# A change to a kernel

A Trainium2 kernel in Tile. Each change is traced through the code before it is run; then its result is given, and at the end why.

## The inputs

From the reference program:

~~~python
D_MODEL = 1024
BATCH = 1
SEQ = 512
DEPTH = 2
EPS = 1e-6
D_FF = 2816
CONV_WIDTH = 4
D_RG = D_MODEL // 2
RG_BLOCKS = 8
RG_C = 8.0
ML_HEADS = 4
D_ML = D_MODEL // 2
ML_HEAD_DIM = D_ML // ML_HEADS
ML_CHUNK = 128
D_AB_IN = 2 * D_RG + 4 * D_ML + 2 * ML_HEADS
NSA_HEADS = 16
NSA_GROUPS = 4
NSA_HEAD_DIM = 64
NSA_KV = NSA_GROUPS * NSA_HEAD_DIM
NSA_WIDTH = NSA_HEADS * NSA_HEAD_DIM
CMP_BLOCK = 32
CMP_STRIDE = 16
CMP_HIDDEN = 256
SEL_BLOCK = 64
SEL_TOPN = 8
WINDOW = 256
NSA_QBLOCK = 64
NSA_BRANCHES = 3
D_NSA_IN = NSA_WIDTH + 6 * NSA_KV + NSA_BRANCHES * NSA_HEADS
FORCED_SCORE = 1e6
N_EVEN = (DEPTH + 1) // 2
N_ODD = DEPTH // 2
kernel_name = "hybrid_rglru_mlstm_nsa_macaron"
~~~

The reference program's inputs, by name, type and shape:

~~~text
x: float32 [1, 512, 1024]
ffn1_norm: float32 [2, 1024]
ffn1_w_gu: float32 [2, 1024, 5632]
ffn1_w_down: float32 [2, 2816, 1024]
mix_norm: float32 [2, 1024]
ffn2_norm: float32 [2, 1024]
ffn2_w_gu: float32 [2, 1024, 5632]
ffn2_w_down: float32 [2, 2816, 1024]
ab_w_in: float32 [1, 1024, 3080]
rg_conv_w: float32 [1, 4, 512]
rg_conv_b: float32 [1, 512]
rg_w_r: float32 [1, 8, 64, 64]
rg_b_r: float32 [1, 512]
rg_w_i: float32 [1, 8, 64, 64]
rg_b_i: float32 [1, 512]
rg_lambda: float32 [1, 512]
ml_conv_w: float32 [1, 4, 1024]
ml_conv_b: float32 [1, 1024]
ml_b_i: float32 [1, 4]
ml_b_f: float32 [1, 4]
ml_norm: float32 [1, 512]
ab_w_out: float32 [1, 1024, 1024]
nsa_w_in: float32 [1, 1024, 2608]
nsa_pe_k: float32 [1, 32, 64]
nsa_k_w1: float32 [1, 2048, 256]
nsa_k_b1: float32 [1, 256]
nsa_k_w2: float32 [1, 256, 64]
nsa_pe_v: float32 [1, 32, 64]
nsa_v_w1: float32 [1, 2048, 256]
nsa_v_b1: float32 [1, 256]
nsa_v_w2: float32 [1, 256, 64]
nsa_b_gate: float32 [1, 48]
nsa_w_out: float32 [1, 1024, 1024]
final_norm: float32 [1024]
~~~

## The kernel

This version passes the check below. Parts that the changes do not touch are left out, as marked.

~~~python
import math
from contextlib import ExitStack
import concourse.bass as bass
import concourse.tile as tile
from concourse import mybir
F32 = mybir.dt.float32
F32R = mybir.dt.float32r
AF = mybir.ActivationFunctionType
OP = mybir.AluOpType
P = 128
T = 512
NT = T // P
D = 1024
KT = D // P
DFF = 2816
JT = DFF // P
# ... lines 17 to 24 stand in the diff
PRM = {}
def _prm_columns():
    n = 0
    for name, w in (
        ("ffn1_norm0", 8), ("ffn1_norm1", 8), ("mix_norm0", 8), ("mix_norm1", 8),
        ("ffn2_norm0", 8), ("ffn2_norm1", 8), ("final_norm", 8),
        ("rg_conv_w", 16), ("rg_conv_b", 4), ("rg_b_r", 4), ("rg_b_i", 4),
        ("ml_conv_w", 32), ("ml_conv_b", 8), ("ml_norm", 4), ("ml_b_i", 1), ("ml_b_f", 1),
        ("k_b1", 2), ("v_b1", 2), ("pe_k", 16), ("pe_v", 16), ("b_gate", 1),
    ):
        PRM[name] = n
# ... lines 36 to 42 stand in the diff
        bp = ctx.enter_context(tc.tile_pool(name="bp", bufs=1))
        wp = ctx.enter_context(tc.tile_pool(name="wp", bufs=3))
        tp = ctx.enter_context(tc.tile_pool(name="tp", bufs=2))
        pp = ctx.enter_context(tc.tile_pool(name="pp", bufs=8, space=bass.MemoryType.PSUM))
        X = [cp.tile([P, T], F32, name=f"X{i}", tag=f"X{i}") for i in range(KT)]
        prm = cp.tile([P, NPRM], F32, name="prm")
        ones = cp.tile([P, 2], F32, name="ones")
        ident = cp.tile([P, P], F32, name="ident")
# ... lines 51 to 60 stand in the diff
            c = PRM[name] + i
            return prm[:rows, c:c + 1]
        def psum():
            return pp.tile([P, T], F32, name="ps", bufs=PSB)
# ... lines 65 to 70 stand in the diff
        nc.gpsimd.affine_select(out=ident, in_=ident, compare_op=OP.not_equal, fill=1.0,
                                base=0, pattern=[[-1, P]], channel_multiplier=1)
        def operand(b):
            x = slots((b, b + 1, b + 2, b + 3), F32R, "x")
            return x[:8], x[8:]
        def prep(i, g, x, sq=True):
            gc = col(g, i)
            xh, xl = x[0][i], x[1][i]
            nc.scalar.activation(xh, X[i], AF.Copy, scale=gc)
            nc.vector.scalar_tensor_tensor(xl, X[i], gc, xh.bitcast(F32), op0=OP.mult, op1=OP.subtract)
            if sq:
                square(i)
        def square(i, add=True):
            if i == 0:
                nc.scalar.activation(acc, X[i], AF.Square)
            else:
                sq = tp.tile([P, T], F32, name="t2", bufs=3)
                nc.scalar.activation(sq, X[i], AF.Square)
# ... lines 89 to 94 stand in the diff
        def rsqrt(dst, ms, root):
            t = tp.tile([P, 16], F32, name="rt")[:, :ms.shape[1]]
            nc.vector.reciprocal(dst, root)
            nc.vector.scalar_tensor_tensor(t, dst, -0.5, dst, op0=OP.mult, op1=OP.mult)
            nc.vector.tensor_mul(t, t, ms)
            nc.vector.scalar_tensor_tensor(dst, t, 1.5, dst, op0=OP.add, op1=OP.mult)
        def rms_sum(parts):
            ps = psum()
            for t in range(NT):
                for n, s in enumerate(parts):
                    nc.tensor.matmul(ps[:, 2 * t:2 * t + 2], s[:, t * P:(t + 1) * P], ones,
                                     start=n == 0, stop=n == len(parts) - 1)
            ms = tp.tile([P, NT], F32, name="ms")
            root = tp.tile([P, NT], F32, name="root")
# ... lines 109 to 114 stand in the diff
                nc.tensor.matmul(ps[:, t * P:(t + 1) * P], Rcol[:, t:t + 1].to_broadcast([P, P]), ident,
                                 start=True, stop=True)
            nc.scalar.activation(R, ps, AF.Copy)
            return ps
        def rms():
            rms_sum([acc])
            rms_row()
        def wraw(src, n=CW):
            raw = wp.tile([P, CW], F32, name="raw", bufs=2)
            nc.sync.dma_start(raw[:, :n], src)
            return raw
        def wload(src, n=CW, eng=None):
            with tc.high_priority(offset=AHEAD):
                raw = wraw(src, n)
                hi = wp.tile([P, CW], F32R, name="whi")
                lo = wp.tile([P, CW], F32R, name="wlo")
# ... lines 131 to 140 stand in the diff
            for k in range(KT):
                mm3(ps, hi[:, k * P:(k + 1) * P], lo[:, k * P:(k + 1) * P], x[0][k], x[1][k],
                    k == 0, k == KT - 1)
            return ps
        early = {}
        def ahead(x, name, ids):
            with tc.manual_schedule(engines=PE_ONLY):
                for i in ids:
                    if i == ids[-1]:
                        rms_sum([acc])
                    early[name, i] = proj(a[name][i], x)
                rms_row()
        def proj_steps(src, x, eng, got):
            hi, lo = wload(src, eng=eng)
            ps = psum()
            for k in range(KT):
                mm3(ps, hi[:, k * P:(k + 1) * P], lo[:, k * P:(k + 1) * P], x[0][k], x[1][k],
                    k == 0, k == KT - 1)
# ... lines 159 to 161 left out
            for _ in got[0]:
                pass
            got[0] = got[1](ps)
            yield
        def fm(x, name, i, eng=None, ps=None):
            return early.pop((name, i), None) or proj(a[name][i], x, eng, ps)
        def proj_tok(src, x):
            pss = [psum() for _ in range(NT)]
            for c in range(KT // 2):
                hi, lo = wload(src[c])
                for kk in range(2):
                    k = 2 * c + kk
                    wh, wl = hi[:, kk * T:(kk + 1) * T], lo[:, kk * T:(kk + 1) * T]
                    for t in range(NT):
                        xh = x[0][k][:, t * P:(t + 1) * P]
                        xl = x[1][k][:, t * P:(t + 1) * P]
                        nc.tensor.matmul(pss[t], xh, wh, start=k == 0, stop=False)
# ... lines 179 to 189 stand in the diff
                nc.vector.tensor_mul(t1, pg, R)
# ... lines 191 to 244 stand in the diff
            QT, KTr, SO = (blk(b, F32, n)[:, :4 * T] for b, n in ((8, "qT"), (9, "kT"), (10, "so")))
            V1, NUM = (blk(b, F32, n).rearrange("p (c h e) -> p c h e", c=NT, h=NH)
                       for b, n in ((11, "v1"), (12, "num")))
            hs = slots((13,), F32, "hs")
            misc = blk(14, F32, "misc")
            EP, KQ = slots((15,), F32, "ep"), slots((16,), F32, "kq")
            qT = QT.rearrange("p (h t) -> p h t", h=NH)
            kT = KTr.rearrange("p (h t) -> p h t", h=NH)
            sig_o = SO.rearrange("p (h t) -> p h t", h=NH)
            C = misc[:, :NH * 129].rearrange("p (h e) -> p h e", h=NH)
            h4 = lambda s: s.rearrange("p (h t) -> p h t", h=NH)
            mask = cp.tile([P, P], F32, name="mlmask")
            nc.gpsimd.memset(mask, 0.0)
            nc.gpsimd.affine_select(out=mask, in_=mask, compare_op=OP.is_ge, fill=BIG,
                                    base=0, pattern=[[1, P]], channel_multiplier=-1)
            sel = [ident[0:4, h:h + 1].to_broadcast([4, P]) for h in range(NH)]
            sp = cp.tile([P, 4], F32, name="sp")
            w1 = cp.tile([P, 4], F32, name="spw1")
# ... lines 263 to 290 left out
                y = tp.tile([P, T], F32, name="t2", bufs=3)
                conv(ps, "rg_conv_w", i, 4, "rg_conv_b", rg[i % 2], y)
            def rg_gate(i):
                xc, r, gx = rg[i % 2], rg[2 + i % 2], rg[4 + i]
                for wi, bias, dst in ((0, "rg_b_r", r), (1, "rg_b_i", gx)):
                    pg = psum2()
# ... lines 297 to 343 left out
                y = tp.tile([P, T], F32, name="t2", bufs=3)
                dst = qT[:, i] if i < 4 else kT[:, i - 4]
                conv(ps, "ml_conv_w", i, 8, "ml_conv_b", dst, y)
                z = tp.tile([P, T], F32, name="t1", bufs=3)
# ... lines 348 to 351 left out
                z = tp.tile([P, T], F32, name="t1", bufs=3)
# ... lines 353 to 357 left out
                z = tp.tile([P, T], F32, name="t1", bufs=3)
# ... lines 359 to 392 left out
                    Dt = h4(tp.tile([P, T], F32, name="t2", bufs=3))
# ... lines 394 to 422 left out
            YB = [blk(b, F32R, n)[:, :4 * T].rearrange("p (h t) -> p h t", h=NH) for b, n in ((6, "ybh"), (7, "ybl"))]
# ... lines 424 to 432 left out
            for c in range(NT):
                nc.scalar.activation(sqr[:, c], hn[:, c], AF.Square)
            nc.vector.tensor_reduce(ss, sqr, axis=mybir.AxisListType.X, op=OP.add)
            nc.vector.tensor_scalar(ss, ss, 1.0 / 128, EPS, op0=OP.mult, op1=OP.add)
            root = tp.tile([P, 16], F32, name="root16")
            nc.scalar.activation(root, ss.rearrange("p c h -> p (c h)"), AF.Sqrt)
            rsqrt(fac.rearrange("p c h -> p (c h)"), ss.rearrange("p c h -> p (c h)"), root)
            for i in range(4):
                rg_out(i)
            roots(yah[3].bitcast(F32))
            for c in range(NT):
                cs = slice(c * P, (c + 1) * P)
                nc.vector.tensor_mul(hn[:, c], hn[:, c], fac[:, c].unsqueeze(2).to_broadcast([P, NH, P]))
                py = psum2()
                for h in range(NH):
                    nc.tensor.transpose(h4(py)[:, h], hn[:, c, h], ident)
                z = h4(tp.tile([P, T], F32, name="t2", bufs=3))
                nc.vector.tensor_mul(z, h4(py), sig_o[:, :, cs])
# ... lines 451 to 458 stand in the diff
            KH = slots((4,), F32R, "kh")
            b5, b6, b7 = (blk(b, F32R, f"k{b}") for b in (5, 6, 7))
            KL = [b5[:, m * T:(m + 1) * T] for m in range(2)]
            VC = b5[:, 2 * T:3 * T].rearrange("p (g e) -> p g e", g=NG)
            kw = [t[:, n * 576:(n + 1) * 576] for t in (b6, b7) for n in range(3)]
            KWH, KWL = kw[0:4], kw[4:6]
            V = [t[:, n * 1024:(n + 1) * 1024].rearrange("p (b g e) -> p b g e", b=2, g=NG)
                 for t in (blk(b, F32R, f"v{b}") for b in (8, 9)) for n in range(2)]
            PB = [blk(b, F32, f"pb{b}") for b in (14, 15, 16)]
# ... lines 468 to 471 left out
            gate = PB[0][:, 1792:1984].rearrange("p (t c) -> p t c", t=NT)
            MC = PB[1][:, 1792:1920].rearrange("p (t n) -> p t n", t=NT)
# ... lines 474 to 478 left out
            nc.gpsimd.affine_select(out=masks[:, 4 * P:], in_=masks[:, 4 * P:], compare_op=OP.is_ge, fill=BIG,
                                    base=0, pattern=[[-1, P]], channel_multiplier=1)
            nc.gpsimd.affine_select(out=masks[:, 0:P], in_=masks[:, 0:P], compare_op=OP.is_ge, fill=BIG,
                                    base=-1, pattern=[[1, P]], channel_multiplier=-1)
# ... lines 483 to 485 left out
            nc.gpsimd.affine_select(out=MC, in_=MC, compare_op=OP.is_ge, fill=BIG,
                                    base=-31, pattern=[[P, NT], [-16, 32]], channel_multiplier=1)
            nc.gpsimd.memset(valid0, 1.0)
            nc.gpsimd.affine_select(out=valid0, in_=valid0, compare_op=OP.is_ge, fill=0.0,
                                    base=-31, pattern=[[0, 2]], channel_multiplier=1)
# ... lines 491 to 499 left out
            def cmp_hidden(kv, w1, pe, b1):
# ... lines 501 to 506 left out
                p2 = [psum2(), psum2()]
# ... lines 508 to 557 left out
                y = tp.tile([P, T], F32, name="t1", bufs=3)
# ... lines 559 to 568 left out
            def values():
                pss = proj_tok(a["nsa_v"], x)
                for t in range(NT):
                    pv = pss[t].rearrange("p (b g e) -> p b g e", b=2, g=NG)
                    nc.scalar.activation(V[t][:, :, :, 0:H2], pv, AF.Copy, scale=Rcol[:, t:t + 1])
                    nc.vector.scalar_tensor_tensor(V[t][:, :, :, H2:P], pv, Rcol[:, t:t + 1],
                                                   V[t][:, :, :, 0:H2].bitcast(F32), op0=OP.mult, op1=OP.subtract)
            def gates():
                ps = proj(a["nsa_fm"][8], x)
                gz = tp.tile([P, T], F32, name="t1", bufs=3)
# ... lines 579 to 593 left out
                y = tp.tile([P, T], F32, name="t1", bufs=3)
# ... lines 595 to 621 left out
            def scores(u):
# ... lines 623 to 656 left out
                def last():
# ... lines 658 to 670 left out
            def outputs(u):
                g, qb, par = u
# ... lines 673 to 675 left out
                blocks = [(1, V[k][:, 0, g], k * P) for k in range(qb + 1)]
                blocks += [(2, V[k][:, 1, g], (k - kb0) * P) for k in range(kb0, qb + 1)]
                pairs = [blocks[n:n + 2] for n in range(0, len(blocks), 2)] + [[(0, VC[0:32, g], 0)]]
                parts, po = {}, []
                def turn(n):
                    pair = pairs[n]
                    kk = 32 if pair[0][0] == 0 else P
# ... lines 683 to 688 left out
                    ph = tp.tile([P, T], F32, name="t1", bufs=3).bitcast(F32R)
                    pl = tp.tile([P, T], F32, name="t2", bufs=3).bitcast(F32R)
# ... lines 691 to 695 left out
                def add(n):
                    if n == 0:
                        po.append(psum2())
                    kk, ph, pl = parts.pop(n)
                    for m, (_, v, _) in enumerate(pairs[n]):
                        ms = slice(m * 2 * P, (m + 1) * 2 * P)
                        nc.tensor.matmul(po[0][:, :2 * P], v, ph[:kk, ms], start=n == 0 and m == 0, stop=False)
                        nc.tensor.matmul(po[0][:, :2 * P], v, pl[:kk, ms], start=False,
                                         stop=n == len(pairs) - 1 and m == len(pairs[n]) - 1)
                    if n < len(pairs) - 1:
                        return
                    if g not in OB:
                        OB[g] = blk((12, 13, 0, 1)[g], F32R, f"o{g}")[:, :4 * T].rearrange("p (k t) -> p k t", k=4)
                    if par == 0:
                        sums[0] = tp.tile([P, 2 * P], F32, name="o", bufs=1)
                    o, own, oth = sums[0], half[par], half[1 - par]
                    nc.scalar.activation(o[own], po[0][oth, :2 * P], AF.Copy)
                    nc.vector.tensor_add(o[own], po[0][own, :2 * P], o[own])
                    if par == 1:
                        oh, ol = OB[g][:, 0:2, qs], OB[g][:, 2:4, qs]
                        o = o.rearrange("p (k t) -> p k t", k=2)
                        nc.vector.tensor_copy(oh, o)
# ... lines 718 to 726 stand in the diff
                        mm3(ps, hi[:, k * P:(k + 1) * P], lo[:, k * P:(k + 1) * P], ob[:, k % 2], ob[:, 2 + k % 2],
# ... lines 728 to 735 stand in the diff
                    cmp_in(kv, m)
            hk, hv = cmp_hidden(0, "k_w1", "pe_k", "k_b1"), cmp_hidden(1, "v_w1", "pe_v", "v_b1")
            for f in (lambda: keys(0, 0), lambda: keys(1, 0), values, gates):
                next(hk)
                f()
# ... lines 741 to 747 left out
            def fillers():
                got = [iter(()), None]
                for f, n, m in ((query_parts, 11, (2,)), (query_parts, 12, (3,)), (key_parts, 5, (0, 1)),
                                (key_parts, 7, (1, 1)), (query_parts, 13, (4,)), (query_parts, 14, (5,)),
                                (query_parts, 15, (6,)), (query_parts, 16, (7,))):
                    got[1] = lambda ps, f=f, m=m: f(*m, ps)
                    yield from proj_steps(a["nsa_fm"][n], x, nc.gpsimd, got)
# ... lines 755 to 761 stand in the diff
                    left[0] -= 1
                    next(work, None)
                elif left[1]:
                    left[1] -= 1
                    next(more)
            with tc.manual_schedule(engines=PE_ONLY):
# ... lines 768 to 772 left out
                for n, u in enumerate(units):
                    ou = outputs(u)
                    sc = scores(units[n + 2]) if n + 2 < len(units) else []
                    end, rest = (17, left[0]) if n < 17 else (len(units), left[1])
                    fl = [fill] * -(-rest // (end - n))
# ... lines 778 to 781 left out
                    at = 0
                    for k, (turn, add) in enumerate(ou):
                        turn()
                        to = -(-len(items) * (k + 1) // len(ou))
                        for f in items[at:to]:
                            f()
                        at = to
                        late.append(add)
                        if len(late) > 1:
                            late.pop(0)()
                for f in late:
                    f()
                while left[1]:
                    fill()
# ... lines 796 to 809 stand in the diff
                nc.tensor.matmul(ps[:, :P], ident, ident, start=True, stop=True)
        w0 = [tuple(wp.tile([P, CW], dt, name=nm, bufs=b) for nm, dt, b in
                    (("raw", F32, 2), ("whi", F32R, None), ("wlo", F32R, None))) for _ in range(2)]
        src = a["wgu"][0][0]
        cuts = (0, 1, 4, 8)
        def piece(n):
            cs = slice(cuts[n] * P, cuts[n + 1] * P)
            for w in range(2):
                raw, hi, lo = w0[w]
                nc.sync.dma_start(raw[:, cs], src[w][:, cs])
                nc.scalar.activation(hi[:, cs], raw[:, cs], AF.Copy)
                (nc.gpsimd if n and w else nc.vector).tensor_sub(lo[:, cs], raw[:, cs], hi[:, cs].bitcast(F32))
# ... lines 822 to 865 stand in the diff
    f = np.float32
    r = {}
    r["xT"] = v["x"][0].T.reshape(KT, P, T).transpose(1, 0, 2)
    def mtiles(w):
# ... lines 870 to 876 left out
    for n in range(2):
        for nm in ("ffn1", "ffn2"):
            gus.append(mtiles(v[nm + "_w_gu"][n]).reshape(2, JT, P, D).transpose(1, 0, 2, 3))
            wds.append(mtiles(v[nm + "_w_down"][n]))
    r["wgu"], r["wd"] = np.stack(gus), np.stack(wds)
# ... lines 882 to 889 left out
    r["ab_out"] = mtiles(v["ab_w_out"][0])
    gates = np.zeros((P, 8, P), f)
    for wi, nm in enumerate(("rg_w_r", "rg_w_i")):
        for b in range(8):
            lo = 64 * (b % 2)
# ... lines 895 to 900 left out
    r["nsa_out"] = mtiles(v["nsa_w_out"][0])
# ... lines 902 to 906 left out
    prm = np.zeros((P, NPRM), f)
    def put(name, cols):
        cols = np.asarray(cols)
        prm[:cols.shape[0], PRM[name]:PRM[name] + cols.shape[1]] = cols
# ... lines 911 to 941 left out
~~~

## The check

Each version is built for the chip and then run in the instruction-level simulator with its race detector on. The run must end, and the outputs must be finite and agree with the reference within bounds. A version can fail by a data race, a semaphore race, a deadlock, NaN or inf, wrong values, a read of memory that it has not written, or a refusal by the build. The simulator fills memory that was never written with NaN and refuses most reads of bytes that still belong to an earlier tile. Tile gives a tile its slot at its first write; tiles of one tag take their slots in the order in which the code first writes them, while other ready work may be reordered; a deadlock over slots is found when the kernel is built.

## Change 1, to the kernel above

~~~diff
--- before.py
+++ after.py
@@ -17,8 +17,11 @@
 EPS = 1e-6
 BIG = 1e30
 CW = 1024
-BW = 4 * 516
+BW = {11: 4 * 516, 12: 4 * 516, 14: 4 * 516}
 AHEAD = 90
+SAHEAD = 230
+EV = 320
+H = T // 2
 PSB = 5
 NCMP = 31
 PE_ONLY = {mybir.EngineType.PE}
@@ -36,7 +39,7 @@
         n += w
     return n
 NPRM = _prm_columns()
-def build(tc, a, out, stages=("f0a", "ab", "f0b", "f1a", "nsa", "f1b")):
+def build(tc, a, out):
     nc = tc.nc
     with ExitStack() as ctx:
         cp = ctx.enter_context(tc.tile_pool(name="cp", bufs=1))
@@ -51,10 +54,11 @@
         eps = cp.tile([P, 1], F32, name="eps")
         warm = cp.tile([P, 1], F32, name="warm")
         acc = cp.tile([P, T], F32, name="acc")
+        ng = cp.tile([P, 48], F32, name="ng")
         R = cp.tile([P, T], F32, name="R")
         Rcol = cp.tile([P, NT], F32, name="Rcol")
         def blk(i, dt, name):
-            return bp.tile([P, BW], dt, name=name, tag=f"b{i}")
+            return bp.tile([P, BW.get(i, 4 * T)], dt, name=name, tag=f"b{i}")
         def slots(blocks, dt, name):
             return [t[:, s * T:(s + 1) * T] for t in (blk(b, dt, f"{name}{b}") for b in blocks) for s in range(4)]
         def col(name, i=0, rows=P):
@@ -65,6 +69,7 @@
         def psum2():
             return pp.tile([P, T], F32, name="pt", bufs=8 - PSB)
         nc.scalar.dma_start(prm, a["prm"])
+        nc.scalar.activation(ng, prm[:, 0:48], AF.Copy, scale=-1.0)
         nc.vector.memset(ones, 1.0)
         nc.vector.memset(eps, EPS)
         nc.gpsimd.memset(ident, 0.0)
@@ -89,6 +94,16 @@
                 if add:
                     nc.gpsimd.tensor_add(acc, acc, sq)
                 return sq
+        def square_half(i, t):
+            ts = slice(t * H, (t + 1) * H)
+            if i == 0:
+                nc.scalar.activation(acc[:, ts], X[i][:, ts], AF.Square)
+                return None
+            sq = tp.tile([P, T], F32, name="t2", bufs=3)[:, :H]
+            nc.scalar.activation(sq, X[i][:, ts], AF.Square)
+            if i < KT - 1:
+                nc.gpsimd.tensor_add(acc[:, ts], acc[:, ts], sq)
+            return sq
         def roots(after):
             nc.scalar.activation(warm, after[:, 0:1], AF.Sqrt, scale=0.0, bias=eps)
         roots(eps)
@@ -109,6 +124,25 @@
             nc.scalar.activation(root, ps[:, 0:2 * NT:2], AF.Sqrt, scale=1.0 / D, bias=eps)
             nc.vector.tensor_scalar(ms, ps[:, 0:2 * NT:2], 1.0 / D, EPS, op0=OP.mult, op1=OP.add)
             rsqrt(Rcol, ms, root)
+        def rms_sum_half(t, sq):
+            ps = psum()
+            for c in range(2):
+                n = 2 * t + c
+                nc.tensor.matmul(ps[:, 2 * c:2 * c + 2], acc[:, n * P:(n + 1) * P], ones, start=True, stop=False)
+                nc.tensor.matmul(ps[:, 2 * c:2 * c + 2], sq[:, c * P:(c + 1) * P], ones, start=False, stop=True)
+            ms = tp.tile([P, NT], F32, name="ms")[:, :2]
+            root = tp.tile([P, NT], F32, name="root")[:, :2]
+            nc.scalar.activation(root, ps[:, 0:4:2], AF.Sqrt, scale=1.0 / D, bias=eps)
+            nc.vector.tensor_scalar(ms, ps[:, 0:4:2], 1.0 / D, EPS, op0=OP.mult, op1=OP.add)
+            rsqrt(Rcol[:, 2 * t:2 * t + 2], ms, root)
+        def rms_row_half(t):
+            ps = psum2()
+            for c in range(2):
+                n = 2 * t + c
+                nc.tensor.matmul(ps[:, c * P:(c + 1) * P], Rcol[:, n:n + 1].to_broadcast([P, P]), ident,
+                                 start=True, stop=True)
+            nc.scalar.activation(R[:, t * H:(t + 1) * H], ps[:, :H], AF.Copy)
+            return ps[:, :H]
         def rms_row():
             ps = psum2()
             for t in range(NT):
@@ -131,10 +165,10 @@
                 nc.scalar.activation(hi[:, :n], raw[:, :n], AF.Copy)
                 (eng or nc.vector).tensor_sub(lo[:, :n], raw[:, :n], hi[:, :n].bitcast(F32))
             return hi, lo
-        def mm3(ps, wh, wl, xh, xl, start, stop):
-            nc.tensor.matmul(ps, wh, xh, start=start, stop=False)
-            nc.tensor.matmul(ps, wh, xl, start=False, stop=False)
-            nc.tensor.matmul(ps, wl, xh, start=False, stop=stop)
+        def mm3(ps, wh, wl, xh, xl, start, stop, on=False):
+            nc.tensor.matmul(ps, wh, xh, start=start, stop=False, skip_group_check=on)
+            nc.tensor.matmul(ps, wh, xl, start=False, stop=False, skip_group_check=on)
+            nc.tensor.matmul(ps, wl, xh, start=False, stop=stop, skip_group_check=on)
         def proj(src, x, eng=None, ps=None):
             hi, lo = wload(src, eng=eng)
             ps = ps or psum()
@@ -179,11 +213,179 @@
                         nc.tensor.matmul(pss[t], xl, wh, start=False, stop=False)
                         nc.tensor.matmul(pss[t], xh, wl, start=False, stop=k == KT - 1)
             return pss
-        def ffn(wgu, wd, x, hb, nxt, first=None):
-            hs = slots(hb, F32R, "h")
-            HH, HL = hs[0::2], hs[1::2]
-            at = 19 if first else 15
-            wait = []
+        QS = ("B11", "Q7", "Q6", "B21", "Q4", "Q5", "B22")
+        class Quarters:
+            halves = True
+            def __init__(self, gname, qb, fb):
+                self.g, self.qb, self.fb = gname, qb, fb
+                self.Q, self.sq = {}, {}
+                f1, f2 = (blk(b, F32, f"qf{b}")[:, :4 * T].rearrange("p (s k t) -> p s k t", s=2, k=4)
+                          for b in fb[:2])
+                self.xg, self.d7, self.b11, self.b21 = f1[:, 0], f1[:, 1], f2[:, 0], f2[:, 1]
+            def tile(self, i, t):
+                self.sq[t] = square_half(i, t)
+                if t:
+                    self.early(i)
+            def early(self, i):
+                g, n = col(self.g, i), ng[:, PRM[self.g] + i:PRM[self.g] + i + 1]
+                if i < 4:
+                    nc.scalar.activation(self.xg[:, i], X[i][:, H:], AF.Copy, scale=g)
+                else:
+                    nc.vector.scalar_tensor_tensor(self.d7[:, i - 4], X[i][:, H:], n, self.xg[:, i - 4],
+                                                   op0=OP.mult, op1=OP.add)
+            def split(self, name, src, parts=1):
+                t = blk(self.qb[QS.index(name)], F32R, f"q{name}")
+                hi, lo = (t[:, n * 4 * H:(n + 1) * 4 * H].rearrange("p (k t) -> p k t", k=4) for n in range(2))
+                for n in range(parts):
+                    ks = slice(n * 4 // parts, (n + 1) * 4 // parts)
+                    nc.scalar.activation(hi[:, ks], src[:, ks], AF.Copy)
+                    nc.vector.tensor_sub(lo[:, ks], src[:, ks], hi[:, ks].bitcast(F32))
+                self.Q[name] = hi, lo
+            def first(self):
+                for i in range(KT):
+                    n = ng[:, PRM[self.g] + i:PRM[self.g] + i + 1]
+                    nc.vector.scalar_tensor_tensor((self.b11, self.b21)[i // 4][:, i % 4], X[i][:, :H], n, R[:, :H],
+                                                   op0=OP.mult, op1=OP.mult)
+                    if i == 3:
+                        self.split("B11", self.b11)
+            def mid(self):
+                with tc.high_priority(offset=60):
+                    rms_sum_half(0, self.sq[0])
+                    rms_row_half(0)
+                    self.first()
+                    self.split("B21", self.b21)
+            def second(self, row, parts):
+                f3 = blk(self.fb[2], F32, "qf3")[:, :4 * T].rearrange("p (s k t) -> p s k t", s=2, k=4)
+                q6, q4 = f3[:, 0], f3[:, 1]
+                for n in range(parts):
+                    ks = slice(n * 4 // parts, (n + 1) * 4 // parts)
+                    nc.vector.tensor_mul(self.d7[:, ks], self.d7[:, ks],
+                                         row.unsqueeze(1).to_broadcast([P, 4 // parts, H]))
+                nc.gpsimd.tensor_mul(self.xg, self.xg, R[:, H:].unsqueeze(1).to_broadcast([P, 4, H]))
+                self.split("Q7", self.d7, parts)
+                nc.vector.scalar_tensor_tensor(q6, self.b11, -1.0, self.d7, op0=OP.mult, op1=OP.subtract)
+                self.split("Q6", q6)
+                nc.gpsimd.tensor_add(self.b11, self.xg, self.b11)
+                nc.vector.scalar_tensor_tensor(q4, self.b21, -1.0, q6, op0=OP.mult, op1=OP.subtract)
+                self.split("Q4", q4)
+                nc.gpsimd.tensor_sub(self.xg, self.d7, self.xg)
+                self.split("Q5", self.b11)
+                self.split("B22", self.xg)
+        class Rows:
+            halves = False
+            def __init__(self, gname, base):
+                self.g, self.x = gname, operand(base)
+            def tile(self, i, t):
+                prep(i, self.g, self.x)
+        def closing(prod, upd, fin):
+            for t in range(2 if fin.halves else 1):
+                ts = slice(t * H, (t + 1) * H) if fin.halves else slice(0, T)
+                for i in range(KT):
+                    ps = psum()[:, :ts.stop - ts.start]
+                    prod(i, ps, ts)
+                    upd(i, ps, ts)
+                    fin.tile(i, t)
+                    if t and i == 2:
+                        fin.mid()
+        turns = [0, 0]
+        def parts(m):
+            at = turns[0] % 5
+            turns[0] += 1
+            if at < 3:
+                return wp.tile([P, CW], F32R, name="whi"), wp.tile([P, CW], F32R, name="wlo")
+            t = blk(parts.blocks[at - 3], F32R, f"wx{at}")
+            return t[:, :CW], t[:, CW:2 * CW]
+        def quartered(w, rb):
+            ra, rc = (blk(rb[2 * (turns[1] % 2) + i], F32, f"r{i}")[:, :4 * T].rearrange("p (s c) -> p s c", s=4)
+                      for i in range(2))
+            turns[1] += 1
+            nc.sync.dma_start(ra[:, 0:4:3], w[0].rearrange("p (s c) -> p s c", s=2))
+            nc.sync.dma_start(rc[:, 3], w[1][:, :T])
+            nc.sync.dma_start(rc[:, 0], w[1][:, T:])
+            nc.gpsimd.tensor_add(ra[:, 1], ra[:, 0], rc[:, 3])
+            nc.gpsimd.tensor_add(rc[:, 1], rc[:, 0], rc[:, 3])
+            nc.gpsimd.tensor_add(ra[:, 2], ra[:, 0], rc[:, 1])
+            nc.gpsimd.tensor_add(rc[:, 2], ra[:, 3], ra[:, 2])
+            return {"B11": ra[:, 0:1], "Q7": ra[:, 1:2], "Q6": ra[:, 2:3], "B21": ra[:, 3:4], "Q4": rc[:, 0:1],
+                    "Q5": rc[:, 1:2], "B22": rc[:, 2:3], ("B11", "Q7"): ra[:, 0:2], ("Q6", "B21"): ra[:, 2:4],
+                    ("Q7", "Q6"): ra[:, 1:3], ("Q4", "Q5"): rc[:, 0:2]}
+        def into(jobs):
+            hi, lo = parts(len(jobs))
+            at = 0
+            for W, src, names in jobs:
+                cs = slice(at * T, (at + len(names)) * T)
+                src = src.rearrange("p s c -> p (s c)")
+                nc.scalar.activation(hi[:, cs], src, AF.Copy)
+                nc.vector.tensor_sub(lo[:, cs], src, hi[:, cs].bitcast(F32))
+                for name in names:
+                    W[name] = hi[:, at * T:(at + 1) * T], lo[:, at * T:(at + 1) * T]
+                    at += 1
+        class Pair:
+            def __init__(self, Q, down):
+                self.Q, self.down, self.W = Q, down, {}
+            def load(self, w, rb):
+                with tc.high_priority(offset=SAHEAD):
+                    q = quartered(w, rb)
+                    for names in (("B11", "Q7"), ("Q6", "B21"), ("Q4", "Q5"), ("B22",)):
+                        if names[0] not in self.W and names[-1] not in self.W:
+                            into([(self.W, q[names if len(names) > 1 else names[0]], names)])
+                return self
+            def product(self, ps, name, start):
+                wh, wl = self.W[name]
+                xh, xl = self.Q[name]
+                for k in range(4):
+                    ks = slice(k * P, (k + 1) * P)
+                    mm3(ps[:, :H], wh[:, ks], wl[:, ks], xh[:, k], xl[:, k], start and k == 0, k == 3, not start)
+            def p1(self):
+                self.a, self.t1 = psum(), tp.tile([P, T], F32, name="t1", bufs=3)
+                self.product(self.a, "B11", True)
+                with tc.high_priority(offset=EV):
+                    nc.scalar.activation(self.t1[:, :H], self.a[:, :H], AF.Copy)
+            def p2(self):
+                b = psum()
+                self.product(b, "B21", True)
+                with tc.high_priority(offset=EV):
+                    nc.vector.tensor_add(self.t1[:, :H], b[:, :H], self.t1[:, :H])
+                nc.scalar.activation(self.t1[:, :H], self.t1[:, :H], AF.Silu, scale=-1.0)
+            def p7(self):
+                self.e, self.t2 = psum2(), tp.tile([P, T], F32, name="t2", bufs=3)
+                self.product(self.e, "Q7", True)
+                with tc.high_priority(offset=EV):
+                    nc.scalar.activation(self.t2[:, H:], self.e[:, :H], AF.Copy)
+            def p6(self):
+                self.product(self.a, "Q6", False)
+                with tc.high_priority(offset=EV):
+                    nc.scalar.activation(self.t2[:, :H], self.a[:, :H], AF.Copy)
+            def p4(self):
+                self.product(self.e, "Q4", False)
+                with tc.high_priority(offset=EV):
+                    nc.vector.tensor_add(self.t2[:, :H], self.e[:, :H], self.t2[:, :H])
+            def p5(self):
+                self.product(self.a, "Q5", False)
+                with tc.high_priority(offset=EV):
+                    nc.vector.tensor_add(self.t2[:, H:], self.a[:, :H], self.t2[:, H:])
+            def p3(self):
+                self.product(self.a, "B22", False)
+                with tc.high_priority(offset=EV):
+                    nc.scalar.activation(self.t1[:, H:], self.a[:, :H], AF.Silu, scale=-1.0)
+                with tc.high_priority(offset=EV // 2):
+                    nc.vector.tensor_mul(self.t2, self.t1, self.t2)
+                    self.down(self.t2)
+        def ffn(wgu, wd, x, quarters, lay, fin, first=None):
+            hb, rb, parts.blocks = lay
+            NH = 2 * len(hb)
+            H4 = {}
+            def hpart(j):
+                b = hb[j % NH // 2]
+                if b not in H4:
+                    H4[b] = slots((b,), F32R, "h")
+                return H4[b][2 * (j % 2):2 * (j % 2) + 2]
+            def downs(j):
+                def down(t2):
+                    hh, hl = hpart(j)
+                    nc.scalar.activation(hh, t2, AF.Copy)
+                    nc.vector.tensor_sub(hl, t2, hh.bitcast(F32))
+                return down
             def hidden(j, pg, pu):
                 t1 = tp.tile([P, T], F32, name="t1", bufs=3)
                 t2 = tp.tile([P, T], F32, name="t2", bufs=3)
@@ -191,54 +393,123 @@
                 nc.scalar.activation(t1, t1, AF.Silu)
                 nc.vector.tensor_mul(t2, pu, R)
                 nc.vector.tensor_mul(t2, t1, t2)
-                hh, hl = HH[j], HL[j]
-                nc.scalar.activation(hh, t2, AF.Copy)
-                nc.vector.tensor_sub(hl, t2, hh.bitcast(F32))
-            for j in range(JT):
-                (gh, gl), (uh, ul) = first if first and j == 0 else (wload(wgu[j, 0]), wload(wgu[j, 1]))
-                pg, pu = psum(), psum2()
-                seq = [(k, w) for k in range(KT) for w in range(2)]
-                if j:
-                    seq.sort(key=lambda e: e[1])
-                with tc.manual_schedule(engines=PE_ONLY) if j < 2 else ExitStack():
-                    for n, (k, w) in enumerate(seq):
-                        ks = slice(k * P, (k + 1) * P)
-                        ps, hi, lo = ((pg, gh, gl), (pu, uh, ul))[w]
-                        mm3(ps, hi[:, ks], lo[:, ks], x[0][k], x[1][k], k == 0, k == KT - 1)
-                        if 16 * j + n == at:
-                            rms_sum([acc])
-                        if 16 * j + n == at + 5:
-                            rms_row()
-                wait.append((j, pg, pu))
-                if 16 * j + 15 < at + 5:
-                    continue
-                for args in wait:
-                    hidden(*args)
-                wait.clear()
-            roots(HH[JT - 1].bitcast(F32))
-            for i in range(KT):
-                ps = psum()
-                for c0 in range(0, JT, 8):
-                    n = min(8, JT - c0)
-                    hi, lo = wload(wd[i, :, c0 * P:(c0 + n) * P], n * P)
-                    for k in range(n):
-                        kk = c0 + k
-                        mm3(ps, hi[:, k * P:(k + 1) * P], lo[:, k * P:(k + 1) * P], HH[kk], HL[kk],
-                            kk == 0, kk == JT - 1)
-                nc.vector.scalar_tensor_tensor(X[i], ps, 0.5, X[i], op0=OP.mult, op1=OP.add)
-                nxt(i)
-        def out_proj(w, yh, yl, nxt, lead):
-            for i0, n in ((0, lead), *((i, 1) for i in range(lead, KT))):
-                ts = [(i, *wload(w[i]), psum()) for i in range(i0, i0 + n)]
-                for half in range(2):
-                    for _, hi, lo, ps in ts:
-                        for k in range(4 * half, 4 * half + 4):
-                            mm3(ps, hi[:, k * P:(k + 1) * P], lo[:, k * P:(k + 1) * P], yh[k], yl[k],
-                                k == 0, k == KT - 1)
-                for i, _, _, ps in ts:
-                    nc.vector.tensor_add(X[i], ps, X[i])
-                    nxt(i)
-        def ab(x, nxt):
+                return j, t2
+            Q = quarters.Q
+            pairs = {}
+            left = []
+            if x:
+                start, at, wait = 3, 19, []
+                for j in range(start):
+                    (gh, gl), (uh, ul) = first if j == 0 else (wload(wgu[j, 0]), wload(wgu[j, 1]))
+                    pg, pu = psum(), psum2()
+                    seq = [(k, w) for k in range(KT) for w in range(2)]
+                    if j:
+                        seq.sort(key=lambda e: e[1])
+                    with tc.manual_schedule(engines=PE_ONLY):
+                        for n, (k, w) in enumerate(seq):
+                            ks = slice(k * P, (k + 1) * P)
+                            ps, hi, lo = ((pg, gh, gl), (pu, uh, ul))[w]
+                            mm3(ps, hi[:, ks], lo[:, ks], x[0][k], x[1][k], k == 0, k == KT - 1)
+                            if 16 * j + n == at:
+                                rms_sum([acc])
+                            if 16 * j + n == at + 5:
+                                rms_row()
+                    wait.append((j, pg, pu))
+                    if j == 1:
+                        for i in range(KT):
+                            quarters.early(i)
+                        quarters.first()
+                        for args in wait:
+                            j, t2 = hidden(*args)
+                            downs(j)(t2)
+                        wait.clear()
+                j, t2 = hidden(*wait[0])
+                quarters.split("B21", quarters.b21)
+                quarters.second(R[:, H:], 1)
+                downs(j)(t2)
+            else:
+                start = 3
+                pairs = {j: Pair(Q, downs(j)) for j in range(start)}
+                for p, j in ((pairs[j], j) for j in range(start)):
+                    hi, lo = wload(wgu[j, 0])
+                    p.W["B11"], p.W["B21"] = (hi[:, :T], lo[:, :T]), (hi[:, T:], lo[:, T:])
+                p0, p1, p2 = pairs.values()
+                with tc.high_priority(offset=SAHEAD):
+                    q0, q1 = quartered(wgu[0], rb), quartered(wgu[1], rb)
+                    for name in ("Q7", "Q6", "Q4", "Q5", "B22"):
+                        into([(p0.W, q0[name], (name,)), (p1.W, q1[name], (name,))])
+                    q2 = quartered(wgu[2], rb)
+                    for names in (("Q7", "Q6"), ("Q4", "Q5"), ("B22",)):
+                        into([(p2.W, q2[names if len(names) > 1 else names[0]], names)])
+                with tc.manual_schedule(engines=PE_ONLY):
+                    p0.p1()
+                    p0.p2()
+                    with tc.high_priority(offset=EV):
+                        rms_sum_half(1, quarters.sq[1])
+                    p1.p1()
+                    p1.p2()
+                    with tc.high_priority(offset=EV):
+                        row = rms_row_half(1)
+                        quarters.second(row, 2)
+                    p2.p1()
+                    p2.p2()
+                    for f in (p0.p7, p1.p7, p0.p6, p1.p6, p0.p4, p1.p4, p0.p5, p1.p5, p2.p7, p0.p3, p2.p6, p1.p3,
+                              p2.p4, p2.p5):
+                        f()
+                left = [p2.p3]
+            for j0 in range(0, JT, NH):
+                j1 = min(JT, j0 + NH)
+                with tc.manual_schedule(engines=PE_ONLY):
+                    for j in range(max(start, j0), j1):
+                        p = Pair(Q, downs(j)).load(wgu[j], rb)
+                        end = j == j1 - 1
+                        p.p1()
+                        p.p7()
+                        for f in left:
+                            f()
+                        p.p6()
+                        p.p2()
+                        if end:
+                            p.p5()
+                            p.p4()
+                            p.p3()
+                        else:
+                            p.p4()
+                            p.p5()
+                        left = [] if end else [p.p3]
+                if j1 == JT:
+                    roots(hpart(JT - 1)[0].bitcast(F32))
+                def prod(i, ps, ts):
+                    hi, lo = wload(wd[i, :, j0 * P:j1 * P], (j1 - j0) * P)
+                    for k in range(j1 - j0):
+                        mm3(ps, hi[:, k * P:(k + 1) * P], lo[:, k * P:(k + 1) * P], *(h[:, ts] for h in hpart(k)),
+                            k == 0, k == j1 - j0 - 1)
+                def upd(i, ps, ts):
+                    nc.vector.scalar_tensor_tensor(X[i][:, ts], ps, 0.5, X[i][:, ts], op0=OP.mult, op1=OP.add)
+                if j1 == JT:
+                    closing(prod, upd, fin)
+                else:
+                    for i in range(KT):
+                        ps = psum()
+                        prod(i, ps, slice(0, T))
+                        upd(i, ps, slice(0, T))
+        def out_proj(w, yh, yl, fin, lead):
+            for t in range(2):
+                ts = slice(t * H, (t + 1) * H)
+                lead = lead if t == 0 else 1
+                for i0, n in ((0, lead), *((i, 1) for i in range(lead, KT))):
+                    tiles = [(i, *wload(w[i]), psum()[:, :H]) for i in range(i0, i0 + n)]
+                    for half in range(2):
+                        for _, hi, lo, ps in tiles:
+                            for k in range(4 * half, 4 * half + 4):
+                                mm3(ps, hi[:, k * P:(k + 1) * P], lo[:, k * P:(k + 1) * P], yh[k][:, ts], yl[k][:, ts],
+                                    k == 0, k == KT - 1)
+                    for i, _, _, ps in tiles:
+                        nc.vector.tensor_add(X[i][:, ts], ps, X[i][:, ts])
+                        fin.tile(i, t)
+                        if t and i == 2:
+                            fin.mid()
+        def ab(x, fin):
             NH = 4
             yah, yal = slots((4,), F32R, "yah"), slots((5,), F32R, "yal")
             rg = slots((6, 7), F32, "rg")
@@ -451,8 +722,8 @@
                 yh, yl = YB[0][:, :, cs], YB[1][:, :, cs]
                 nc.scalar.activation(yh, z, AF.Copy)
                 nc.vector.tensor_sub(yl, z, yh.bitcast(F32))
-            out_proj(a["ab_out"], yah + [YB[0][:, h] for h in range(NH)], yal + [YB[1][:, h] for h in range(NH)], nxt, 3)
-        def nsa(x, nxt):
+            out_proj(a["ab_out"], yah + [YB[0][:, h] for h in range(NH)], yal + [YB[1][:, h] for h in range(NH)], fin, 3)
+        def nsa(x, fin):
             NG, NR, H2 = 4, 4, 64
             top, bot = slice(0, H2), slice(H2, P)
             half = (top, bot)
@@ -718,9 +989,9 @@
                         nc.gpsimd.tensor_sub(ol, o, oh.bitcast(F32))
                 return [(lambda n=n: turn(n), lambda n=n: add(n)) for n in range(len(pairs))]
             probs = {}
-            def out_half(m, nxt):
+            def out_half(m):
                 for i in range(KT):
-                    hi, lo = wload(a["nsa_out"][i][:, m * 4 * P:(m + 1) * 4 * P], 4 * P, None if m else nc.gpsimd)
+                    hi, lo = wload(a["nsa_out"][i][:, m * 4 * P:(m + 1) * 4 * P], 4 * P, nc.gpsimd)
                     ps = psum()
                     for k in range(4):
                         ob = OB[2 * m + k // 2]
@@ -728,8 +999,12 @@
                             k == 0, k == 3)
                         yield
                     nc.vector.tensor_add(X[i], ps, X[i])
-                    if nxt:
-                        nxt(i)
+            def out_prod(i, ps, ts):
+                hi, lo = wload(a["nsa_out"][i][:, 4 * P:], 4 * P)
+                for k in range(4):
+                    ob = OB[2 + k // 2]
+                    mm3(ps, hi[:, k * P:(k + 1) * P], lo[:, k * P:(k + 1) * P], ob[:, k % 2, ts], ob[:, 2 + k % 2, ts],
+                        k == 0, k == 3)
             ahead(x, "nsa_fm", (0, 1, 2, 3))
             for kv in range(2):
                 for m in range(2):
@@ -755,7 +1030,7 @@
                 for _ in got[0]:
                     yield
             units = [(g, qb, par) for g in range(NG) for qb in range(NT) for par in range(2)]
-            work, more = fillers(), out_half(0, None)
+            work, more = fillers(), out_half(0)
             left = [64 + 5, 32]
             def fill():
                 if left[0]:
@@ -796,14 +1071,10 @@
             for _ in more:
                 pass
             roots(OB[3][:, 0].bitcast(F32))
-            for _ in out_half(1, nxt):
-                pass
+            closing(out_prod, lambda i, ps, ts: nc.vector.tensor_add(X[i][:, ts], ps, X[i][:, ts]), fin)
         plan = {"f0a": "ffn1_norm0", "ab": "mix_norm0", "f0b": "ffn2_norm0",
                 "f1a": "ffn1_norm1", "nsa": "mix_norm1", "f1b": "ffn2_norm1"}
-        stages = list(stages)
-        last = []
-        base = 0
-        x = operand(base)
+        x = operand(3)
         ps = psum()
         with tc.manual_schedule(engines=PE_ONLY):
             for _ in range(10):
@@ -822,44 +1093,48 @@
             for i in range(cuts[n], cuts[n + 1]):
                 if i:
                     nc.sync.dma_start(X[i], a["xT"][:, i])
-                prep(i, plan[stages[0]], x, False)
+                prep(i, plan["f0a"], x, False)
         nc.sync.dma_start(X[0], a["xT"][:, 0])
         for n in range(len(cuts) - 1):
             piece(n)
-        first = [w[1:] for w in w0] if stages[0] == "f0a" else None
+        first = [w[1:] for w in w0]
         for i in range(KT):
             square(i)
-        for n, st in enumerate(stages):
-            nbase = 4 if st == "nsa" else base
-            xn = []
-            def nxt(i, n=n, nbase=nbase, xn=xn):
-                if n + 1 == len(stages):
-                    sq = square(i, i < KT - 1)
-                    if i == KT - 1:
-                        last.append(sq)
-                    nc.vector.tensor_scalar(X[i], X[i], col("final_norm", i), None, op0=OP.mult)
-                else:
-                    if not xn:
-                        xn.append(operand(nbase))
-                    prep(i, plan[stages[n + 1]], xn[0])
-            if st == "ab":
-                ab(x, nxt)
-            elif st == "nsa":
-                nsa(x, nxt)
-            else:
-                f = {"f0a": 0, "f0b": 1, "f1a": 2, "f1b": 3}[st]
-                hb = list(range(4, 15)) if base == 0 else list(range(4)) + list(range(8, 15))
-                ffn(a["wgu"][f], a["wd"][f], x, hb, nxt, first if n == 0 else None)
-            base = nbase
-            x = xn[0] if xn else None
-        rms_sum([acc, last[0]])
-        ps = rms_row()
-        for i in range(KT):
-            if i in (2, 4, 6):
-                nc.gpsimd.tensor_mul(X[i], X[i], R)
-            else:
-                nc.vector.tensor_mul(X[i], X[i], ps)
-            nc.sync.dma_start(out[:, i], X[i])
+        class Output:
+            halves = True
+            sq = {}
+            def tile(self, i, t):
+                ts = slice(t * H, (t + 1) * H)
+                self.sq[t] = square_half(i, t)
+                nc.vector.tensor_scalar(X[i][:, ts], X[i][:, ts], col("final_norm", i), None, op0=OP.mult)
+            def put(self, t):
+                ts = slice(t * H, (t + 1) * H)
+                rms_sum_half(t, self.sq[t])
+                ps = rms_row_half(t)
+                for i in range(KT):
+                    if i in (2, 4, 6):
+                        nc.gpsimd.tensor_mul(X[i][:, ts], X[i][:, ts], R[:, ts])
+                    else:
+                        nc.vector.tensor_mul(X[i][:, ts], X[i][:, ts], ps)
+                    nc.sync.dma_start(out[:, i, ts], X[i][:, ts])
+            def mid(self):
+                self.put(0)
+        qb = tuple(range(7))
+        lay = ((7, 8, 9, 10), (13, 14, 15, 16), (11, 12))
+        quarters = Quarters(plan["f0a"], qb, (10, 9, 8))
+        rows = Rows(plan["ab"], 0)
+        ffn(a["wgu"][0], a["wd"][0], x, quarters, lay, rows, first)
+        quarters = Quarters(plan["f0b"], qb, (10, 9, 8))
+        ab(rows.x, quarters)
+        following = Quarters(plan["f1a"], qb, (10, 6, 8))
+        ffn(a["wgu"][1], a["wd"][1], None, quarters, lay, following)
+        rows = Rows(plan["nsa"], 0)
+        ffn(a["wgu"][2], a["wd"][2], None, following, lay, rows)
+        quarters = Quarters(plan["f1b"], (4, 5, 6, 7, 14, 15, 16), (13, 12, 3))
+        nsa(rows.x, quarters)
+        end = Output()
+        ffn(a["wgu"][3], a["wd"][3], None, quarters, ((2, 3, 12, 13), (8, 9, 10, 11), (0, 1)), end)
+        end.put(1)
 def layout(inputs):
     import numpy as np
     v = {k: np.asarray(x) for k, x in inputs.items()}
~~~

### Trace

1. Hunks in order.
   - Constants: `BW` becomes a dict (blocks 11, 12, 14 keep 2064 columns, the rest 2048), and `SAHEAD`, `EV`, `H=256` are added.
   - `build` loses `stages`. `ng` [P,48] is added. `blk` uses the dict.
   - `square_half`, `rms_sum_half`, `rms_row_half` are added: tags t2, ps, pt, ms, root, and halves of `acc`, `Rcol`, `R`.
   - `mm3` gains `skip_group_check`.
   - `Quarters`, `Rows`, `closing`, `parts`, `quartered`, `into`, `Pair` and a new `ffn` use blocks 0-16, whi/wlo, t1/t2, ps/pt.
   - `out_proj` and the second half of the nsa output (`out_prod`) run by token halves. The driver is unrolled and `Output` added.

2. Is the seven-product algebra right? Weights: `ra0`=A11, `ra3`=A12 (gate), `rc3`=A21, `rc0`=A22 (up). Then ra1=A11+A21, rc1=A21+A22, ra2=A11+A21+A22, rc2=ra3+ra2. Activations: b11=-B11, b21=-B21, d7=B12-B22, q6=-b11-d7=B11-B12+B22, Q5=B12-B11, q4=-b21-q6=B21-B11+B12-B22, and the last `xg`=d7-xg=-B22.
   - Gate, first half: P1+P2=-(A11B11+A12B21), undone by `AF.Silu, scale=-1.0`.
   - Up, first half: P1+P6 plus P7+P4. A11 cancels, A21 keeps B11, A22 keeps B21. Correct.
   - Up, second half: P7 plus P1+P6+P5. A21 keeps B12, A22 keeps B22. Correct.
   - Gate, second half: bank `a` with P3 added gives -(A11B12+A12B22), again negated. Values close.

3. Does bank `a` hold the sum each reader expects? `p1` starts with `start=True`; p6, p5, p3 pass start False. The PSUM page says a matmul without the first flag adds where the bit is set; P1 set those 256 columns and nothing else starts a group in that tile. In the loop the order is p1, p7, p6, p2, p4, p5, then p3 after the next p1 and p7. `t2[:, :H]` takes `a` between p6 and p5, and Tile orders the later matmul after that read. `e` is copied before Q4 adds onto it. At a group's end p5 and p4 touch disjoint halves of `t2`. Every half of t1 and t2 is written before `tensor_mul(self.t2, self.t1, self.t2)`.

4. Do half-width statistics read the right data? For t=1: n=2,3 of `acc`, and `sq` from i=7, which `square_half` leaves unadded. `Rcol[:, 2:4]` and R[:, 256:512] follow. In f0a `square(i)` adds all eight and the full `rms_sum([acc])` is used. Consistent.

5. Can t2 (three slots) jam? sq[0] lives from t=0,i=7 until `fin.mid()` at t=1,i=2; only i=1 and i=2 take t2 between, and i=1's is freed by the add into `acc`. sq[1] is read by `rms_sum_half(1)`, which stands on TensorE before p0.p7. Then p0, p1, p2 take three, and j=3's p7 needs p0's, freed through p0.p3. Closes. t1 likewise: three, then j=3.

6. PSUM slots. ps: a0, b0, rms, a1, b1, then a2 reuses b0's and p2's b reuses the rms slot; five suffice. pt: row, e0, e1, and e2 needs one of them freed. `row` is read by the d7 multiply, on which Q7 itself depends, and by the copy into R. No cycle. In f0a pu0, pu1, row fill pt; pu2 needs one of them freed, and row is freed by the copy into R. Fine.

7. Weight slots: whi has 3 and wx 2. The 19 f0a loads call `parts` 76 times, so f0b starts at 1: Q7 and Q6 in whi, Q4 in wx3, Q5 in wx4, B22 in whi, then p2's three in whi, whi, wx3. The whi sequence is W0, W1, W2, X1, X2, X5, Y1, Y2: Y1 waits for p1.p7, Y2 for p1.p6, Y3 for p1.p4, and all of these stand before p2.p7 or p2.p3 on TensorE. j=3 takes wx4 after p1.p5 and whi after p1.p3, p2.p6, p2.p5. f1a starts at 160%5=0: whi,whi,whi,wx3,wx4,whi,whi,whi; Y3 waits for p1.p4. f1b starts at 244%5=4: wx4,whi,whi,whi,wx3,wx4,whi,whi; Y1 waits for p1.p7. Later pairs use four of five, with one pending B22. No wait points forward.

8. Raw pairs alternate over `rb`; q2 waits for q0's readers, the last being the B22 split, which needs only a slot freed by p2.p2 or earlier. Y1 is needed after that. Acyclic.

9. Do block tags collide?
   - f0a: x sits in 3-6; B11 goes to block 0 at j=1, while B21, Q4, Q5, B22 go to 3-6 after x's last matmul at j=2. qf3 in block 8 ends before `downs(2)` writes h8, since `second` precedes it.
   - Closing f0a: rows in 0-3, after the last Q reads. `Rows` is constructed earlier, yet the slot comes at first write.
   - ab closing: f1 in 10 (`so`, dead), f2 in 9, Q4-B22 over yah/yal/YB only in `second`, after out_proj.
   - f0b closing: `early` writes block 10 while h is read. The last group has six parts, `hpart(0..5)`, blocks 7, 8, 9; block 10 is free. f2 in 6 replaces a dead Q, and B22 later takes 6 after `self.split("Q5", self.b11)`, f2's last read.
   - nsa closing: `out_prod` reads OB[2], OB[3] in 0, 1; f1 and f2 take 13 and 12, whose OB[0], OB[1] ended with `more`. wx for f1b waits on 0 and 1.
   - Final ffn: h in 2, 3, 12, 13; qf3 in 3 precedes h3.

10. Widths: V1 and NUM need 4·4·129=2064, blocks 11 and 12; kept. Others shown stay at or below 2048 (576·3, 1024·2, 1984). The omitted uses of the pb blocks cannot be checked. Space: 14 blocks lose 64 bytes each (896), `ng` adds 192; it shrinks.

11. Operand rules. GpSimd multiplies by `R`, an SBUF tile, never `row`. VectorE takes one PSUM input in p2, p4, p5 and in `row` multiplies, within the PSUM page's limit of one. `ng` is written from `prm` columns 0-47, which are the first six eight-wide norms. What `skip_group_check` does and the call of `build` lie outside the printed lines.

12. Output: `tensor_scalar` scales X after `square_half` reads it; `put(0)` at t=1,i=2 touches columns 0-255 only, all eight final by then; `end.put(1)` closes the rest. In `out_proj` each ts is matched on yh, yl, X.

13. Weighing: algebra, accumulation, slots and block lives all close. The riskiest access is block 10 written by `early` during f0b's closing, closed by `for k in range(j1 - j0)` with six parts. Residual risk lies in slot scheduling, and in rounding through seven products, though the hi/lo split keeps the errors small. The forecast is a pass.

Verdict before the run: it passes the check (chance of passing: 82 in 100).

### Result

The version passed the check. It also gave the right result on a Trainium2 chip.

## Why change 1 passed

A near version deadlocked:

~~~text
DeadlockException: Deadlock detected!
Tile r1_823 (needed by I-825, InstDMACopy from kernel.py::303) is waiting for a slot of tag 'b16' of pool 'bp' (bufs=1); all of that tag's slots are held by r1_576.
Tile raw_1150 (needed by I-1151, InstDMACopy from kernel.py::158) is waiting for a slot of tag 'raw' (without tag= or offset=, a tile's tag is its name) of pool 'wp' (bufs=2); all of that tag's slots are held by raw_1086, raw_1118.
Tile r0_945 (needed by I-947, InstDMACopy from kernel.py::302) is waiting for a slot of tag 'b13' of pool 'bp' (bufs=1); all of that tag's slots are held by r0_699.
[cut]
~~~

From that version to this one (the hunks that bear on the fault; 4 others are left out):

~~~diff
--- before.py
+++ after.py
@@ -390,5 +394,5 @@
                 nc.vector.tensor_mul(t2, pu, R)
                 nc.vector.tensor_mul(t2, t1, t2)
-                downs(j)(t2)
+                return j, t2
             Q = quarters.Q
             pairs = {}
@@ -417,8 +421,11 @@
                         quarters.first()
                         for args in wait:
-                            hidden(*args)
+                            j, t2 = hidden(*args)
+                            downs(j)(t2)
                         wait.clear()
-                hidden(*wait[0])
+                j, t2 = hidden(*wait[0])
+                quarters.split("B21", quarters.b21)
                 quarters.second(R[:, H:], 1)
+                downs(j)(t2)
             else:
                 start = 3
~~~

The easiest place to break is block 8 in `f0a`. `Quarters(plan["f0a"], qb, (10, 9, 8))` makes `qf3` a tile of tag `b8`; with `hb` = (7, 8, 9, 10), part j=2 also goes to `hb[1]`, block 8. The pool has one slot per tag, and tiles of a tag take it in the order the code writes them.

The passing code keeps `t2` from `hidden(*wait[0])`, runs `quarters.second(R[:, H:], 1)`, and only then `downs(j)(t2)`. So `qf3` comes and goes before `h8` is written.

The near version ended `hidden` with `downs(j)(t2)`, ahead of `second`. `h8` then held the slot until the down products read it. Those come after the pairs j=3 to 7, whose Q6, Q4 and later operands come out of `second`, which was waiting for `h8`: a cycle.

The message prints only what likely queues behind that: `r1_823` waiting for `r1_576` on `b16`, `r0_945` for `r0_699` on `b13`, `raw_1150` for two `raw` tiles. Weights of later pairs were loaded but not used up. The printed part does not name `qf3` or `b8`. The printed hunk also adds a B21 split; its effect alone is not run. The deciding slot rule comes from the stated checks; the order comes from the code.

The trace in hindsight. Step 9 decided it: "qf3 in block 8 ends before `downs(2)` writes h8, since `second` precedes it", which is the order the near version lacked. Recounted: 19·4=76, 76+8+76=160, 160+84=244, last group six parts, 14·64=896 bytes. Step 13 ranked block 10 in `f0b`'s closing as riskiest; its reason holds, but the near run points to block 8, which step 9 had closed. Steps 10 and 11 left the hidden uses of the `pb` blocks and what `skip_group_check` does open; the pass settles that they build and run.

To carry over. When scratch and result tiles share a one-slot tag, compare the order of their first writes with what must run before the earlier one is released, including writes buried in a helper such as `hidden`.
